# Retention head: the state update of the sample batches is rebuilt on row-tiled fp32 matmuls over the padded token layout

A Trainium2 kernel in Tile, reviewed for correctness before it was run.

## The reference

~~~python
import math
import jax, jax.numpy as jnp
from jax import lax
import numpy as np
D_MODEL = 2048
BATCH = 1
SEQ = 256
DEPTH = 1
DEC_BATCH = 8
DEC_SEQ = 8
PAST_LEN = 2048
PAGE_SIZE = 128
MIX_WIDTH = D_MODEL
RET_WIDTH = MIX_WIDTH // 2
CONV_WIDTH = MIX_WIDTH - RET_WIDTH
RET_HEADS = 8
RET_DIM = RET_WIDTH // RET_HEADS
RET_CHUNK = 128
CONV_K = 3
ROPE_BASE = 10000.0
N_MEM = 256
XA_HEADS = 4
XA_DIM = D_MODEL // XA_HEADS
D_FF = -(-8 * D_MODEL // (3 * 256)) * 256
IN_COLS = 4 * RET_WIDTH + 3 * CONV_WIDTH
RMS_EPS = 1e-6
GN_EPS = 1e-5
kernel_name = "hybrid_retention_shortconv_memxattn_step"
def rmsnorm(x, g):
    xf = x.astype(jnp.float32)
    y = xf * lax.rsqrt(jnp.mean(xf * xf, axis=-1, keepdims=True) + RMS_EPS)
    return (y * g.astype(jnp.float32)).astype(x.dtype)
def rotary(x, pos):
    half = x.shape[-1] // 2
    inv = ROPE_BASE ** (-jnp.arange(half, dtype=jnp.float32) / half)
    ang = pos.astype(jnp.float32)[:, None] * inv[None, :]
    cos = jnp.cos(ang)[None, :, None, :]
    sin = jnp.sin(ang)[None, :, None, :]
    x1, x2 = x[..., :half], x[..., half:]
    return jnp.concatenate([x1 * cos - x2 * sin, x1 * sin + x2 * cos], axis=-1)
def retention(q, k, v, s0):
    B, T, H, D = q.shape
    L = RET_CHUNK if T % RET_CHUNK == 0 else T
    n = T // L
    lg = jnp.log(1.0 - 2.0 ** (-5.0 - jnp.arange(H, dtype=jnp.float32)))
    idx = jnp.arange(L, dtype=jnp.float32)
    rel = idx[:, None] - idx[None, :]
    dmask = jnp.exp(jnp.where(rel[None] >= 0, rel[None] * lg[:, None, None], -jnp.inf))
    q_dec = jnp.exp((idx + 1.0)[:, None] * lg[None, :])
    k_dec = jnp.exp((L - 1.0 - idx)[:, None] * lg[None, :])
    chunk_dec = jnp.exp(L * lg)
    def to_chunks(t):
        return jnp.moveaxis(t.reshape(B, n, L, H, D), 1, 0)
    def step(s, inp):
        qc, kc, vc = inp
        scores = jnp.einsum('blhd,bmhd->bhlm', qc, kc) * dmask[None]
        inner = jnp.einsum('bhlm,bmhd->blhd', scores, vc)
        cross = jnp.einsum('blhd,bhde->blhe', qc, s) * q_dec[None, :, :, None]
        s_new = s * chunk_dec[None, :, None, None] + jnp.einsum(
            'blhd,blhe->bhde', kc * k_dec[None, :, :, None], vc)
        return s_new, inner + cross
    s_fin, out = lax.scan(step, s0, (to_chunks(q), to_chunks(k), to_chunks(v)))
    out = jnp.moveaxis(out, 0, 1).reshape(B, T, H, D)
    return out, s_fin
def mixer_sublayer(x, pos, s0, conv_buf, ln_g, w_in, conv_w, gn_g, w_out):
    B, T, _ = x.shape
    h = rmsnorm(x, ln_g)
    z = h @ w_in
    R, C = RET_WIDTH, CONV_WIDTH
    q, k, v, g, bg, cg, hin = jnp.split(
        z, [R, 2 * R, 3 * R, 4 * R, 4 * R + C, 4 * R + 2 * C], axis=-1)
    q = rotary(q.astype(jnp.float32).reshape(B, T, RET_HEADS, RET_DIM), pos)
    k = rotary(k.astype(jnp.float32).reshape(B, T, RET_HEADS, RET_DIM), pos) * (RET_DIM ** -0.5)
    v = v.astype(jnp.float32).reshape(B, T, RET_HEADS, RET_DIM)
    o, s_new = retention(q, k, v, s0.astype(jnp.float32))
    mu = jnp.mean(o, axis=-1, keepdims=True)
    var = jnp.mean(jnp.square(o - mu), axis=-1, keepdims=True)
    on = ((o - mu) * lax.rsqrt(var + GN_EPS)).reshape(B, T, R) * gn_g.astype(jnp.float32)
    ret_out = (jax.nn.silu(g.astype(jnp.float32)) * on).astype(x.dtype)
    u = cg * hin
    u_pad = jnp.concatenate([conv_buf.astype(u.dtype), u], axis=1)
    conv = (conv_w[0] * u_pad[:, :T] + conv_w[1] * u_pad[:, 1:T + 1]
            + conv_w[2] * u_pad[:, 2:T + 2])
    conv_out = bg * conv
    new_buf = u_pad[:, -(CONV_K - 1):]
    mix = jnp.concatenate([ret_out, conv_out], axis=-1) @ w_out
    return x + mix, s_new, new_buf
def memory_kv(mem, ln_mem_g, w_mk, w_mv):
    B, N, _ = mem.shape
    hm = rmsnorm(mem, ln_mem_g)
    mk = (hm @ w_mk).reshape(B, N, XA_HEADS, XA_DIM)
    mv = (hm @ w_mv).reshape(B, N, XA_HEADS, XA_DIM)
    return mk, mv
def memory_xattn_sublayer(x, ln_g, w_xq, w_xo, mk, mv):
    B, T, _ = x.shape
    h = rmsnorm(x, ln_g)
    q = (h @ w_xq).reshape(B, T, XA_HEADS, XA_DIM).astype(jnp.float32)
    s = jnp.einsum('bthd,bnhd->bhtn', q, mk.astype(jnp.float32)) * (XA_DIM ** -0.5)
    p = jax.nn.softmax(s, axis=-1)
    o = jnp.einsum('bhtn,bnhd->bthd', p, mv.astype(jnp.float32)).reshape(B, T, D_MODEL)
    return x + o.astype(x.dtype) @ w_xo
def ffn_sublayer(x, ln_g, w_gate, w_up, w_down):
    h = rmsnorm(x, ln_g)
    return x + (jax.nn.silu(h @ w_gate) * (h @ w_up)) @ w_down
def setup_inputs(seed: int = 0) -> dict:
    key = jax.random.key(seed)
    ks = jax.random.split(key, 24)
    f32 = jnp.float32
    def nrm(k, shape, scale=1.0):
        return jax.random.normal(k, shape, f32) * scale
    def gain(k, shape):
        return 1.0 + 0.05 * jax.random.normal(k, shape, f32)
    return {
        "x_prompt": nrm(ks[0], (BATCH, SEQ, D_MODEL)),
        "x_sample": nrm(ks[1], (DEC_BATCH, DEC_SEQ, D_MODEL)),
        "mem_prompt": nrm(ks[2], (BATCH, N_MEM, D_MODEL)),
        "state_ret": nrm(ks[3], (DEPTH, DEC_BATCH, RET_HEADS, RET_DIM, RET_DIM)),
        "state_conv": nrm(ks[4], (DEPTH, DEC_BATCH, CONV_K - 1, CONV_WIDTH)),
        "cache_mem_k": nrm(ks[5], (DEPTH, DEC_BATCH, N_MEM, XA_HEADS, XA_DIM)),
        "cache_mem_v": nrm(ks[6], (DEPTH, DEC_BATCH, N_MEM, XA_HEADS, XA_DIM)),
        "ln_mix_g": gain(ks[7], (DEPTH, D_MODEL)),
        "w_in": nrm(ks[8], (DEPTH, D_MODEL, IN_COLS), D_MODEL ** -0.5),
        "conv_w": nrm(ks[9], (DEPTH, CONV_K, CONV_WIDTH), CONV_K ** -0.5),
        "ret_gn_g": gain(ks[10], (DEPTH, RET_WIDTH)),
        "w_mix_out": nrm(ks[11], (DEPTH, MIX_WIDTH, D_MODEL), MIX_WIDTH ** -0.5),
        "ln_mem_g": gain(ks[12], (DEPTH, D_MODEL)),
        "ln_xa_g": gain(ks[13], (DEPTH, D_MODEL)),
        "w_xq": nrm(ks[14], (DEPTH, D_MODEL, D_MODEL), D_MODEL ** -0.5),
        "w_mk": nrm(ks[15], (DEPTH, D_MODEL, D_MODEL), D_MODEL ** -0.5),
        "w_mv": nrm(ks[16], (DEPTH, D_MODEL, D_MODEL), D_MODEL ** -0.5),
        "w_xo": nrm(ks[17], (DEPTH, D_MODEL, D_MODEL), D_MODEL ** -0.5),
        "ln_ffn_g": gain(ks[18], (DEPTH, D_MODEL)),
        "w_gate": nrm(ks[19], (DEPTH, D_MODEL, D_FF), D_MODEL ** -0.5),
        "w_up": nrm(ks[20], (DEPTH, D_MODEL, D_FF), D_MODEL ** -0.5),
        "w_down": nrm(ks[21], (DEPTH, D_FF, D_MODEL), D_FF ** -0.5),
        "final_g": gain(ks[22], (D_MODEL,)),
    }
def reference(x_prompt, x_sample, mem_prompt, state_ret, state_conv, cache_mem_k, cache_mem_v,
              ln_mix_g, w_in, conv_w, ret_gn_g, w_mix_out, ln_mem_g, ln_xa_g, w_xq, w_mk, w_mv,
              w_xo, ln_ffn_g, w_gate, w_up, w_down, final_g):
    Bp, Tp, _ = x_prompt.shape
    Bs, Ts, _ = x_sample.shape
    pos_p = jnp.arange(Tp, dtype=jnp.int32)
    pos_s = PAST_LEN + jnp.arange(Ts, dtype=jnp.int32)
    yp, ys = x_prompt, x_sample
    ret_p, ret_s, conv_p, conv_s, mk_p_all, mv_p_all = [], [], [], [], [], []
    for l in range(DEPTH):
        s0_p = jnp.zeros((Bp, RET_HEADS, RET_DIM, RET_DIM), jnp.float32)
        buf0_p = jnp.zeros((Bp, CONV_K - 1, CONV_WIDTH), x_prompt.dtype)
        yp, sp, cp = mixer_sublayer(yp, pos_p, s0_p, buf0_p, ln_mix_g[l], w_in[l], conv_w[l],
                                    ret_gn_g[l], w_mix_out[l])
        ys, ss, cs = mixer_sublayer(ys, pos_s, state_ret[l], state_conv[l], ln_mix_g[l], w_in[l],
                                    conv_w[l], ret_gn_g[l], w_mix_out[l])
        mk_p, mv_p = memory_kv(mem_prompt, ln_mem_g[l], w_mk[l], w_mv[l])
        yp = memory_xattn_sublayer(yp, ln_xa_g[l], w_xq[l], w_xo[l], mk_p, mv_p)
        ys = memory_xattn_sublayer(ys, ln_xa_g[l], w_xq[l], w_xo[l], cache_mem_k[l], cache_mem_v[l])
        yp = ffn_sublayer(yp, ln_ffn_g[l], w_gate[l], w_up[l], w_down[l])
        ys = ffn_sublayer(ys, ln_ffn_g[l], w_gate[l], w_up[l], w_down[l])
        ret_p.append(sp)
        ret_s.append(ss)
        conv_p.append(cp)
        conv_s.append(cs)
        mk_p_all.append(mk_p)
        mv_p_all.append(mv_p)
    y_prompt = rmsnorm(yp, final_g)
    y_sample = rmsnorm(ys, final_g)
    state_ret_prompt = jnp.stack(ret_p)
    state_ret_sample = jnp.stack(ret_s)
    state_conv_prompt = jnp.stack(conv_p)
    state_conv_sample = jnp.stack(conv_s)
    cache_mem_k_prompt = jnp.stack(mk_p_all)
    cache_mem_v_prompt = jnp.stack(mv_p_all)
    return (y_prompt, y_sample, state_ret_prompt, state_ret_sample, state_conv_prompt,
            state_conv_sample, cache_mem_k_prompt, cache_mem_v_prompt)
_drawn_inputs = setup_inputs
def setup_inputs(seed=0):
    import zlib
    import numpy as np
    out = dict(_drawn_inputs(seed))
    spreads = {}
    factors = {'ret_gn_g': 3.284, 'ln_xa_g': 8.0, 'ln_ffn_g': 2.779}
    for name, (base, spread) in spreads.items():
        noise = np.random.default_rng([zlib.crc32(name.encode()), seed]).standard_normal(out[name].shape)
        drawn = base * np.exp(spread * noise) if base else spread * noise
        out[name] = __import__('jax').numpy.asarray(drawn.astype(out[name].dtype))
    for name, factor in factors.items():
        out[name] = (out[name] * factor).astype(out[name].dtype)
    return out
~~~

## The kernel before

This version passed the check below.

Parts that the change does not touch are left out, as marked.

~~~python
from collections import deque
from contextlib import ExitStack
import numpy as np
import concourse.bass as bass
import concourse.tile as tile
from concourse import mybir
from concourse.masks import make_identity
from concourse._compat import with_exitstack
F32 = mybir.dt.float32
F32R = mybir.dt.float32r
AF = mybir.ActivationFunctionType
ALU = mybir.AluOpType
AX = mybir.AxisListType
ENG = mybir.EngineType
PSUM = bass.MemoryType.PSUM
P = 128
D = 2048
KT = D // P
TP = 256
NB, TS = 8, 8
T = TP + NB * TS
NM = 256
H, HD = 8, 128
RW = H * HD
XH, XD = 4, 512
DFF = 5632
PAST = 2048
EPS = 1e-6
GEPS = 1e-5
PADDED = 3 * P
PHASES = ((0, 8), (8, 7), (15, 7))
X_COLS = (256, 256, 512, 512, 512)
RATE_RET = 0.9
US_ROW, US_KV = 0.88, 1.36
KEY_STEP, VALUE_STEP, LANDED = (0.62, 0.70), (3.0, 3.6), 11.0
LN_MIX, LN_XA, LN_FFN, LN_OUT, GN_G, CONV_W = 0, 16, 32, 48, 64, 72
N_ROWS = 96
def decays():
    h = np.arange(H, dtype=np.float32)
    return np.log((1.0 - 2.0 ** (-5.0 - h)).astype(np.float32)).astype(np.float64)
def shape_constants():
    half = HD // 2
    inv = (10000.0 ** (-np.arange(half) / half)).astype(np.float32)
    pos = np.concatenate([np.arange(TP), np.tile(PAST + np.arange(TS), NB)]).astype(np.float32)
# ... lines 45 to 47 left out
    lg = decays()
    scale = HD ** -0.5
    i = np.arange(TP)
    rel = i[None, :] - i[:, None]
# ... lines 52 to 58 left out
    for h in range(H):
        g = lg[h]
        full = np.where(rel >= 0, np.exp(np.maximum(rel, 0) * g), 0.0) * scale
        ret[h, :, 0:256] = full[0:P]
        ret[h, :, 256:384] = full[P:, P:]
        ret[h, :, 384:512] = np.where(live_s, np.exp(np.maximum(rel_s, 0) * g), 0.0) * scale
        for p in range(2):
            mine = real & (b % 2 == p)
            ret[h, :, 512 + P * p:640 + P * p] = np.where(mine, np.exp((t + 1) * g), 0.0)[None, :]
            ret[h, :, 768 + p] = np.exp((TP - 1 - P * p - row) * g) * scale
        ret[h, :, 770] = np.exp((TS - 1 - t) * g) * scale
    own = np.stack([real & (b % 2 == p) for p in range(2)]
                   + [(row % 32 // TS == n) & (row < 96) for n in range(4)]
                   + [row % 32 == q for q in range(32)], 1)
    return rot.astype(np.float32), ret.astype(np.float32), own.astype(np.float32)
class Weights:
    def __init__(self, nc, raw_pool, part_pool, plan, folded, load_ahead, split_ahead):
# ... lines 76 to 84 left out
    def load_to(self, n):
        while self.loaded < min(n, len(self.plan)):
            w, k0, kc, c0, cc = self.plan[self.loaded]
            raw = self.raw_pool.tile([P, kc, cc], F32, tag="w_raw", name=f"w_raw{self.loaded}")
# ... lines 89 to 95 left out
    def split_to(self, n):
        while self.split < min(n, len(self.subs)):
# ... lines 98 to 101 left out
            hi = self.part_pool.tile([P, kc, cc], F32R, tag="w_hi", name=f"w_hi{self.split}")
            lo = self.part_pool.tile([P, kc, cc], F32R, tag="w_lo", name=f"w_lo{self.split}")
            self.nc.scalar.copy(out=hi, in_=src)
            self.nc.vector.tensor_tensor(out=lo, in0=src, in1=hi.bitcast(F32), op=ALU.subtract)
            self.parts[self.split] = (hi, lo)
            self.split += 1
    def next(self):
# ... lines 109 to 112 left out
        hi, lo = self.parts.pop(n)
        return self.plan[c][1] + s, kc, hi, lo
@with_exitstack
def step_kernel(ctx, tc, a, o):
    nc = tc.nc
    V, S, G, PE, DMA, OUT = nc.vector, nc.scalar, nc.gpsimd, nc.tensor, nc.sync, nc.gpsimd
    lg = decays()
    ctx.enter_context(tc.manual_schedule(engines={ENG.PE, ENG.Activation, ENG.DVE}))
    const = ctx.enter_context(tc.tile_pool(name="const", bufs=1))
    state = ctx.enter_context(tc.tile_pool(name="state", bufs=1))
    wraw = ctx.enter_context(tc.tile_pool(name="wraw", bufs=4))
    wpart = ctx.enter_context(tc.tile_pool(name="wpart", bufs=5))
    small = ctx.enter_context(tc.tile_pool(name="small", bufs=2))
    psacc = ctx.enter_context(tc.tile_pool(name="psacc", bufs=4, space=PSUM))
    psmix = ctx.enter_context(tc.tile_pool(name="psmix", bufs=4, space=PSUM))
    count = [0]
    def uid(s):
        count[0] += 1
        return f"{s}_{count[0]}"
    def acc_tile():
        return psacc.tile([P, 512], F32, tag="acc", name=uid("acc"))
    def mix_tile():
        return psmix.tile([P, 512], F32, tag="mix", name=uid("mix"))
# ... lines 136 to 202 left out
    ident = const.tile([P, P], F32, name="ident")
    make_identity(nc, ident)
    ones = const.tile([P, P], F32, name="ones")
    V.memset(ones, 1.0)
    mean_col = const.tile([P, 1], F32, name="mean_col")
    V.memset(mean_col, 1.0 / D)
    neg_half = const.tile([P, 4], F32, name="neg_half")
    V.memset(neg_half, -0.5)
    gains = const.tile([P, N_ROWS], F32, name="gains")
    own = const.tile([P, 38], F32, name="own")
    const.tile([P, 72], F32, name="fill_c")
    x_res = state.tile([P, KT, T], F32, name="x_res")
    a_hi = state.tile([P, KT, T], F32R, name="a_hi")
    a_lo = state.tile([P, KT, T], F32R, name="a_lo")
    def gain(base, k):
        return gains[:, base + k:base + k + 1]
    def split_gain(hi, lo, src, g):
        S.activation(out=hi, in_=src, func=AF.Copy, scale=g)
        V.scalar_tensor_tensor(out=lo, in0=src, scalar=g, in1=hi.bitcast(F32), op0=ALU.mult,
                               op1=ALU.subtract)
    def split(hi, lo, src):
        S.copy(out=hi, in_=src)
        V.tensor_tensor(out=lo, in0=src, in1=hi.bitcast(F32), op=ALU.subtract)
    def inv_root(out, var, eps):
        n = var.shape[-1]
        v = small.tile([P, n], F32, tag="inv_root", name=uid("inv_root"))
        V.tensor_scalar(out=v, in0=var, scalar1=eps, scalar2=None, op0=ALU.add)
        G.tensor_tensor(out=out, in0=v, in1=neg_half[:, 0:n], op=ALU.pow)
    def across(dst, cols, scale=None):
        diags = []
        for j in range(3):
            n = min(P, T - P * j)
            diag = small.tile([P, P], F32, tag="diag", name=uid("diag"), bufs=3)
            V.tensor_scalar(out=diag[:n, :n], in0=ident[:n, :n], scalar1=cols[:n, j:j + 1],
                            scalar2=scale, op0=ALU.mult, op1=ALU.bypass if scale is None else ALU.mult)
            diags.append(diag)
        yield
        ps = mix_tile()
        for j, diag in enumerate(diags):
            n = min(P, T - P * j)
            PE.matmul(ps[:, P * j:P * j + n], ones[:n, :], diag[:n, :n], start=True, stop=True)
        S.copy(out=dst, in_=ps[:, 0:T])
    def token_stats(*sqs):
        tops = [P, P, T - 2 * P]
        ps = [mix_tile() for _ in tops]
        for i, sq in enumerate(sqs):
            for j, n in enumerate(tops):
                PE.matmul(ps[j][:n, 0:1], sq[:, P * j:P * j + n], mean_col, start=(i == 0),
                          stop=(i == len(sqs) - 1))
        v = small.tile([P, 3], F32, tag="tok_v", name=uid("tok_v"))
# ... lines 253 to 256 left out
        r = small.tile([P, 3], F32, tag="tok_r", name=uid("tok_r"))
        G.tensor_tensor(out=r, in0=v, in1=neg_half[:, 0:3], op=ALU.pow)
        return r
    def add_square(sq, x, first):
        if first:
            S.activation(out=sq, in_=x, func=AF.Square)
        else:
            t = small.tile([P, T], F32, tag="sq_t", name=uid("sq_t"), bufs=1)
            S.activation(out=t, in_=x, func=AF.Square)
            G.tensor_tensor(out=sq, in0=sq, in1=t, op=ALU.add)
    r_tab = const.tile([P, T], F32, name="r_tab")
    sq_sum = const.tile([P, T], F32, name="sq_sum")
    mixer = ExitStack()
    mixc = mixer.enter_context(tc.tile_pool(name="mixc", bufs=1))
    r_sq = mixc.tile([P, T], F32, name="r_sq")
    rot_c = mixc.tile([P, T], F32, name="rot_c")
    rot_s = mixc.tile([P, T], F32, name="rot_s")
    conv0 = mixc.tile([P, 8, 2 * NB], F32, name="conv0")
    loading = ExitStack()
    ld = loading.enter_context(tc.tile_pool(name="ld", bufs=1, side="right"))
    rot = ld.tile([P, 2, T], F32, name="rot")
    conv_buf = ld.tile([2 * NB, RW], F32, name="conv_buf")
    ssq_x = ld.tile([P, 3, len(X_COLS)], F32, name="ssq_x")
    V.memset(ssq_x, 0.0)
    rows = [ld.tile([n, P], F32, name=f"rows{i}") for i, n in enumerate((KT, N_ROWS - KT))]
    DMA.dma_start(out=rows[0], in_=a["ln_mix_g"][0].rearrange("(r c) -> r c", c=P))
    for at, name in ((LN_XA, "ln_xa_g"), (LN_FFN, "ln_ffn_g"),
                     (LN_OUT, "final_g"), (GN_G, "ret_gn_g")):
        src = a[name] if name == "final_g" else a[name][0]
        n = src.shape[0] // P
        OUT.dma_start(out=rows[1][at - KT:at - KT + n, :], in_=src.rearrange("(r c) -> r c", c=P))
    OUT.dma_start(out=rows[1][CONV_W - KT:N_ROWS - KT, :],
                  in_=a["conv_w"][0].rearrange("k (r c) -> (k r) c", c=P))
    x_tok = []
    def load_x():
        c0, cc = sum(X_COLS[:len(x_tok)]), X_COLS[len(x_tok)]
        x = ld.tile([P, 3, cc], F32, name=uid("x_tok"))
# ... lines 294 to 306 left out
    DMA.dma_start(out=rot, in_=a["rot"])
    OUT.dma_start(out=own, in_=a["own"])
    DMA.dma_start(out=conv_buf, in_=a["state_conv"][0].rearrange("b k c -> (b k) c"))
    def put_gains(i):
        n0, n = (0, KT) if i == 0 else (KT, N_ROWS - KT)
        ps = mix_tile()
        PE.transpose(ps[:, 0:n], rows[i], ident[0:n, 0:n])
        V.tensor_copy(out=gains[:, n0:n0 + n], in_=ps[:, 0:n])
    def token_squares():
        for c, x in enumerate(x_tok):
            for j in range(3):
                n = min(P, T - P * j)
                junk = ld.tile([P, 512], F32, tag="junk", name=uid("junk"), bufs=2)
                S.activation(out=junk[:n, 0:X_COLS[c]], in_=x[:n, j, :], func=AF.Square,
                             accum_out=ssq_x[:n, j, c:c + 1])
                yield
    def token_tiles(k0):
# ... lines 324 to 327 left out
        for k in (k0, k0 + 1):
            at = P * k - c0
            ps = mix_tile()
            for j in range(3):
                n = min(P, T - P * j)
                PE.transpose(ps[:, P * j:P * j + n], x_tok[c][:n, j, at:at + P], ident[:n, :n])
            made.append(ps)
        for k, ps in zip((k0, k0 + 1), made):
            S.activation(out=a_hi[:, k, :], in_=ps[:, 0:T], func=AF.Copy, scale=gain(LN_MIX, k))
            V.scalar_tensor_tensor(out=a_lo[:, k, :], in0=ps[:, 0:T], scalar=gain(LN_MIX, k),
                                   in1=a_hi[:, k, :].bitcast(F32), op0=ALU.mult, op1=ALU.subtract)
        def keep():
            S.copy(out=x_res[:, k0, :], in_=made[0][:, 0:T])
            V.tensor_copy(out=x_res[:, k0 + 1, :], in_=made[1][:, 0:T])
        return keep
    def token_norms():
        for _ in range(3):
            yield
        s_x = ld.tile([P, 3], F32, name="s_x")
        V.tensor_reduce(out=s_x, in_=ssq_x, axis=AX.X, op=ALU.add)
        V.tensor_scalar(out=s_x, in0=s_x, scalar1=1.0 / D, scalar2=None, op0=ALU.mult)
        r_x = ld.tile([P, 3], F32, name="r_x")
# ... lines 350 to 356 left out
    def conv_start():
        put_gains(1)
        yield
        ps = mix_tile()
        for c in range(8):
            PE.transpose(ps[:, 16 * c:16 * c + 16], conv_buf[:, P * c:P * c + P],
                         ident[0:16, 0:16])
        V.tensor_copy(out=conv0, in_=ps[:, 0:P].rearrange("p (c n) -> p c n", n=16))
        yield
    def product(xh, xl, nk, rate, k_first=0):
        acc = [acc_tile() for _ in range(2)]
        continue_product(acc, xh, xl, nk, rate, 0, nk, k_first)
        return acc
    def continue_product(acc, xh, xl, nk, rate, k_from, k_to, k_first=0):
        done = k_from
        while done < k_to:
            k, kc, hi, lo = ws.next()
            for kk in range(kc):
                i = k - k_first + kk
                for j in range(2):
                    mm3(acc[j][:, 0:T], hi[:, kk, P * j:P * j + P], lo[:, kk, P * j:P * j + P],
                        xh[:, i, :], xl[:, i, :], i == 0, i == nk - 1)
            done += kc
            tick(rate)
            advance(kc * US_ROW)
    def real16(ap):
        return ap.rearrange("p (j r) -> p j r", r=32)[:, :, 0:16]
    def by16(ap):
        return ap.rearrange("p (j r) -> p j r", r=16)
    with tc.tile_pool(name="ret", bufs=2, reuse_waits="tile") as ret:
        def stacked(x, name):
            t = ret.tile([P, 2, P], F32, tag=name, name=uid(name), bufs=1)
            x = x[:, TP:PADDED].rearrange("p (j r) -> p j r", r=32)[:, :, 0:16]
            for g in range(2):
                G.tensor_copy(out=t[:, g, :].rearrange("p (c j r) -> p c j r", c=4, r=16),
                              in_=x[:, 2 * g:2 * g + 2, :].unsqueeze(1).to_broadcast([P, 4, 2, 16]))
            return t
        def retention_head(h, q, k, v, sg):
            cst = ret.tile([P, 771], F32, tag="ret_c", name=uid("ret_c"), bufs=1)
            DMA.dma_start(out=cst, in_=a["ret"][h])
            s0 = ret.tile([P, NB, HD], F32, tag="s0", name=uid("s0"), bufs=1)
            DMA.dma_start(out=s0, in_=a["state_ret"][0, :, h].rearrange("b d e -> d b e"))
            k4, v4 = stacked(k, "k4"), stacked(v, "v4")
            yield
            ps_k, ps_v, ps_s, ps_w = [mix_tile() for _ in range(4)]
            for i in range(2):
                PE.transpose(ps_k[:, P * i:P * i + P], k[:, P * i:P * i + P], ident)
                PE.transpose(ps_k[:, 256 + P * i:384 + P * i], k4[:, i, :], ident)
            for i in range(3):
                PE.transpose(ps_v[:, P * i:P * i + P], v[:, P * i:P * i + P], ident)
            for i in range(2):
                PE.transpose(ps_w[:, P * i:P * i + P], v4[:, i, :], ident)
            PE.matmul(ps_s[:, 0:256], k[:, 0:P], q[:, 0:256], start=True, stop=True)
            PE.matmul(ps_s[:, 256:384], k[:, P:256], q[:, P:256], start=True, stop=True)
            PE.matmul(ps_s[:, 384:512], k[:, 256:384], q[:, 256:384], start=True, stop=True)
            v_tok = ret.tile([P, 3, HD], F32, tag="v_tok", name=uid("v_tok"), bufs=1)
            S.copy(out=v_tok, in_=ps_v[:, 0:PADDED].rearrange("p (i e) -> p i e", e=HD))
            k_tok = ret.tile([P, 2, HD], F32, tag="k_tok", name=uid("k_tok"), bufs=1)
            for i in range(2):
                S.activation(out=k_tok[:, i, :], in_=ps_k[:, P * i:P * i + P], func=AF.Copy,
                             scale=cst[:, 768 + i:769 + i])
            k_st = ret.tile([P, 2, HD], F32R, tag="k_st", name=uid("k_st"), bufs=1)
            v_st = ret.tile([P, 2, HD], F32R, tag="v_st", name=uid("v_st"), bufs=1)
            kw, vw = (t.rearrange("p (g d) -> p g d", d=HD) for t in (ps_k[:, 256:512], ps_w[:, 0:256]))
            dec = cst[:, 770:771]
            S.activation(out=k_st, in_=kw, func=AF.Copy, scale=dec)
            S.copy(out=v_st, in_=vw)
            V.scalar_tensor_tensor(out=k_st[64:96], in0=kw[64:96], scalar=dec[64:96],
                                   in1=k_st[64:96].bitcast(F32), op0=ALU.mult, op1=ALU.subtract)
            V.tensor_tensor(out=v_st[32:64], in0=vw[32:64], in1=v_st[32:64].bitcast(F32),
                            op=ALU.subtract)
            sc = ret.tile([P, 512], F32, tag="sc", name=uid("sc"), bufs=1)
            V.tensor_tensor(out=sc, in0=ps_s, in1=cst[:, 0:512], op=ALU.mult)
            qm = ret.tile([P, 2, P], F32, tag="qm", name=uid("qm"), bufs=1)
            for p in range(2):
                V.tensor_tensor(out=qm[:, p, :], in0=q[:, 256:384],
                                in1=cst[:, 512 + P * p:640 + P * p], op=ALU.mult)
            yield
            yield
            ps_o = mix_tile()
            PE.matmul(ps_o[:, 0:P], sc[:, 0:P], v_tok[:, 0, :], start=True, stop=True)
            PE.matmul(ps_o[:, P:256], sc[:, P:256], v_tok[:, 0, :], start=True, stop=False)
            PE.matmul(ps_o[:, P:256], sc[:, 256:384], v_tok[:, 1, :], start=False, stop=True)
            PE.matmul(ps_o[:, 256:384], sc[:, 384:512], v_tok[:, 2, :], start=True, stop=False,
                      skip_group_check=True)
            for p in range(2):
                for j in range(4):
                    PE.matmul(ps_o[32 * j:32 * j + 32, 256:384], qm[:, p, 32 * j:32 * j + 32],
                              s0[:, 2 * j + p, :], start=False, stop=(p == 1),
                              tile_position=(0, 32 * j), skip_group_check=True)
            st = ret.tile([P, 3, 6], F32, tag="gn_st", name=uid("gn_st"), bufs=1)
            mv = ret.tile([P, 3, 2], F32, tag="gn_mv", name=uid("gn_mv"))
# ... lines 449 to 452 left out
            rs = ret.tile([P, 3], F32, tag="gn_rs", name=uid("gn_rs"))
            inv_root(rs, mv[:, :, 1], GEPS)
            on = ret.tile([P, 3, HD], F32, tag="on", name=uid("on"), bufs=1)
            for i in range(3):
                V.tensor_scalar(out=on[:, i, :], in0=ps_o[:, P * i:P * i + P],
                                scalar1=mv[:, i, 0:1], scalar2=rs[:, i:i + 1],
                                op0=ALU.subtract, op1=ALU.mult)
            yield
            yield
            ps_p = mix_tile()
            PE.matmul(ps_p[:, 0:HD], k_tok[:, 0, :], v_tok[:, 0, :], start=True, stop=False)
            PE.matmul(ps_p[:, 0:HD], k_tok[:, 1, :], v_tok[:, 1, :], start=False, stop=True)
            sp = ret.tile([P, HD], F32, tag="sp", name=uid("sp"), bufs=1)
            S.copy(out=sp, in_=ps_p[:, 0:HD])
            OUT.dma_start(out=o["ret_p"][0, 0, h], in_=sp)
            ps_t = mix_tile()
            for i in range(3):
                PE.transpose(ps_t[:, P * i:P * i + P], on[:, i, :], ident)
            r = ret.tile([P, T], F32, tag="mixed", name=uid("mixed"))
            V.scalar_tensor_tensor(out=r[:, 0:TP], in0=ps_t[:, 0:TP], scalar=gain(GN_G, h),
                                   in1=sg[:, 0:TP], op0=ALU.mult, op1=ALU.mult)
            V.scalar_tensor_tensor(out=by16(r[:, TP:T]), in0=real16(ps_t[:, TP:PADDED]),
                                   scalar=gain(GN_G, h), in1=by16(sg[:, TP:T]), op0=ALU.mult,
                                   op1=ALU.mult)
            split(b_hi[:, h, :], b_lo[:, h, :], r)
            yield
            sn = ret.tile([P, NB, HD], F32, tag="sn", name=uid("sn"), bufs=1)
            for g in range(2):
                v_own = ret.tile([P, 4, HD], F32R, tag="v_own", name=uid("v_own"), bufs=1)
                V.tensor_tensor(out=v_own, in0=v_st.bitcast(F32)[:, g:g + 1, :].to_broadcast([P, 4, HD]),
                                in1=own[:, 2:6].unsqueeze(2).to_broadcast([P, 4, HD]), op=ALU.mult)
                yield
                yield
                ps_n = mix_tile()
                PE.matmul(ps_n, k_st[:, g, :], v_own.rearrange("p n e -> p (n e)"), start=True,
                          stop=True)
                V.scalar_tensor_tensor(out=sn[:, 4 * g:4 * g + 4, :], in0=s0[:, 4 * g:4 * g + 4, :],
                                       scalar=float(np.exp(TS * lg[h])),
                                       in1=ps_n.rearrange("p (n e) -> p n e", e=HD), op0=ALU.mult,
                                       op1=ALU.add)
            OUT.dma_start(out=o["ret_s"][0, :, h].rearrange("b d e -> d b e"), in_=sn)
            yield
        def rotated(acc, name):
            made, out = [], []
            for ps in acc:
                sw = ret.tile([P, T], F32, tag="sw", name=uid("sw"))
                S.copy(out=sw[0:64, :], in_=ps[64:P, 0:T])
                S.copy(out=sw[64:P, :], in_=ps[0:64, 0:T])
                t1 = ret.tile([P, T], F32, tag="t1", name=uid("t1"))
                V.tensor_tensor(out=t1, in0=ps[:, 0:T], in1=rot_c, op=ALU.mult)
                G.tensor_tensor(out=sw, in0=sw, in1=rot_s, op=ALU.mult)
                r = ret.tile([P, PADDED], F32, tag=name, name=uid(name), bufs=4)
                G.memset(r[:, TP:PADDED], 0.0)
                made.append((r, t1, sw))
                out.append(r)
            def sums():
                yield
                for r, t1, sw in made:
                    V.tensor_tensor(out=r[:, 0:TP], in0=t1[:, 0:TP], in1=sw[:, 0:TP], op=ALU.add)
                    V.tensor_tensor(out=real16(r[:, TP:PADDED]), in0=by16(t1[:, TP:T]),
                                    in1=by16(sw[:, TP:T]), op=ALU.add)
                yield
            background.appendleft(sums())
            return out
        def first_product(acc):
            ps = mix_tile()
            for _ in range(6):
                PE.matmul(ps[:, 0:P], ones, ones, start=True, stop=True)
            S.copy(out=gains[:, 0:1], in_=ones[:, 0:1])
            put_gains(0)
            ws.split_ahead = 1
# ... lines 524 to 537 left out
        for pair in range(4):
# ... lines 539 to 552 left out
            for ps in product(a_hi, a_lo, KT, RATE_RET):
                r = ret.tile([P, PADDED], F32, tag="v", name=uid("v"), bufs=4)
                G.memset(r[:, TP:PADDED], 0.0)
                V.tensor_tensor(out=r[:, 0:TP], in0=ps[:, 0:TP], in1=r_tab[:, 0:TP], op=ALU.mult)
                V.tensor_tensor(out=real16(r[:, TP:PADDED]), in0=by16(ps[:, TP:T]),
                                in1=by16(r_tab[:, TP:T]), op=ALU.mult)
                v.append(r)
            for ps in product(a_hi, a_lo, KT, RATE_RET):
                r = ret.tile([P, T], F32, tag="sg", name=uid("sg"), bufs=4)
                V.tensor_tensor(out=r, in0=ps[:, 0:T], in1=r_tab, op=ALU.mult)
                S.activation(out=r, in_=r, func=AF.Silu)
                sg.append(r)
            drain()
            if pair == 0:
                loading.close()
                hold_b = ctx.enter_context(tc.tile_pool(name="hold_b", bufs=1, side="right",
                                                        reuse_waits="tile"))
                b_hi = hold_b.tile([P, KT, T], F32R, name="b_hi")
                b_lo = hold_b.tile([P, KT, T], F32R, name="b_lo")
                hold_b.tile([P, 8], F32, name="fill_b")
# ... lines 573 to 576 left out
        def tail_of(c, u):
            ends = ret.tile([P, 18], F32, tag="ends", name=uid("ends"))
# ... lines 579 to 582 left out
            yield
            ps = mix_tile()
            PE.transpose(ps[0:18, 0:P], ends, ident)
            tail = ret.tile([18, P], F32, tag="tail", name=uid("tail"))
            S.copy(out=tail, in_=ps[0:18, 0:P])
            cs = slice(P * c, P * c + P)
            OUT.dma_start(out=o["conv_p"][0, 0, :, cs], in_=tail[0:2, :])
            OUT.dma_start(out=o["conv_s"][0].rearrange("b k c -> (b k) c")[:, cs],
# ... lines 591 to 604 left out
        for pair in range(4):
            cg = []
            for ps in product(a_hi, a_lo, KT, 1.0):
                r = ret.tile([P, T], F32, tag="sg", name=uid("cg"), bufs=4)
# ... lines 609 to 611 left out
            for i, ps in enumerate(product(a_hi, a_lo, KT, 1.0)):
                c = 2 * pair + i
                u = ret.tile([P, n_u], F32, tag="u", name=uid("u"))
# ... lines 615 to 624 left out
                r = ret.tile([P, T], F32, tag="q", name=uid("cv"), bufs=4)
# ... lines 626 to 628 left out
            for i, ps in enumerate(product(a_hi, a_lo, KT, 1.0)):
                r = ret.tile([P, T], F32, tag="mixed", name=uid("mixed"))
# ... lines 631 to 634 left out
    def residual(g, acc, base, hi, lo):
        for i, ps in enumerate(acc):
            m = 2 * g + i
            V.tensor_tensor(out=x_res[:, m, :], in0=x_res[:, m, :], in1=ps[:, 0:T], op=ALU.add)
            if base is not None:
                split_gain(hi[:, m, :], lo[:, m, :], x_res[:, m, :], gain(base, m))
                add_square(sq_sum, x_res[:, m, :], m == 0)
    def norm_table(scale=None):
        for _ in range(3):
            yield
        r = token_stats(sq_sum)
        for _ in range(2):
            yield
        yield from across(r_tab, r, scale)
        yield
    with tc.tile_pool(name="att", bufs=1, reuse_waits="tile") as att:
        q_p = att.tile([P, KT - 4, TP], F32, name="q_p")
        q_s = att.tile([P, KT, 80], F32, name="q_s")
        G.memset(q_s[:, :, 64:80], 0.0)
        pts = att.tile([P, 2, 2, P], F32, name="pts")
        r_mem = att.tile([P, 2], F32, name="r_mem")
        ssq_mem = att.tile([P, 2, 4], F32, name="ssq_mem")
# ... lines 657 to 659 left out
        def slot():
            return att.tile([P, 1024], F32, tag="slot", name=uid("slot"), bufs=9)
        def misc_tile():
            return att.tile([P, 512], F32, tag="misc", name=uid("misc"), bufs=2)
        def q_room(i):
            return q_p[:, 4 * i:4 * i + 4, :].rearrange("p k t -> p (k t)")
        g_mem = att.tile([P, KT], F32, name="g_mem")
        DMA.dma_start(out=g_mem, in_=a["ln_mem_g"][0].rearrange("(p k) -> p k", p=P))
# ... lines 668 to 695 left out
        def fetch_memory(i):
            t = slot().rearrange("p (n c) -> p n c", n=2)
            for n in range(2):
                at = 64 * i + 32 * n
                OUT.dma_start(out=t[:, n, :], in_=a["mem_prompt"][0, at:at + 32, :]
                              .rearrange("q (d c) -> d q c", d=4))
            return t
        xq_begun, xq_done, heads_ready = [], [], [0]
        def memories():
# ... lines 705 to 712 left out
            for i, t in enumerate(raw):
# ... lines 714 to 716 left out
                for n in range(2):
                    yield 2.0
                    S.activation(out=misc_tile(), in_=t[:, n, :], func=AF.Square,
                                 accum_out=ssq_mem[:, i // 2, 2 * (i % 2) + n:2 * (i % 2) + n + 1])
                used[0] -= i < 3
                yield 4.0
                V.tensor_tensor(out=kt, in0=kt, in1=g_mem.unsqueeze(1).unsqueeze(3)
                                .to_broadcast([P, 2, KT, 32]), op=ALU.mult)
                turned.append(kt)
                yield 4.0
            ps = mix_tile()
            for n in range(4):
                PE.matmul(ps[32 * n:32 * n + 32, 0:2], own[:, 6:38], ssq_mem[:, :, n], start=True,
                          stop=True, tile_position=(0, 32 * n), skip_group_check=True)
            s_mem = att.tile([P, 2], F32, name="s_mem")
            V.tensor_scalar(out=s_mem, in0=ps[:, 0:2], scalar1=1.0 / D, scalar2=None, op0=ALU.mult)
# ... lines 733 to 743 left out
        def transposes(kv):
            ps = mix_tile()
            for d in range(2):
                for n in range(2):
                    PE.transpose(ps[:, NM * d + P * n:NM * d + P * n + P],
                                 kv[:, n, P * d:P * d + P], ident)
            return ps
        def exponents(ps, tag):
            sv = ps.rearrange("p (t n) -> p t n", n=NM)
            mx = att.tile([P, 2], F32, tag="mx" + tag, name=uid("mx"))
            V.tensor_reduce(out=mx, in_=sv, axis=AX.X, op=ALU.max, negate=True)
            e = misc_tile().rearrange("p (t n) -> p t n", n=NM)
            sm = att.tile([P, 2], F32, tag="sm" + tag, name=uid("sm"))
            for i in range(2):
                S.activation(out=e[:, i, :], in_=sv[:, i, :], func=AF.Exp, bias=mx[:, i:i + 1],
                             scale=1.0, accum_out=sm[:, i:i + 1])
            rc = att.tile([P, 2], F32, tag="rc" + tag, name=uid("rc"))
            V.reciprocal(out=rc, in_=sm)
            return e, rc
        def part(ap, r, p):
            return ap.rearrange("p (j r) -> p j r", r=r)[:, :, 8 * p:8 * p + 8]
        def turn_keys():
            kts = []
            for _ in range(4):
# ... lines 768 to 772 left out
                yield 2.4
            return kts
        def sample_scores(h, ss, p, kts):
            for d in range(4):
                for j in range(4):
                    PE.matmul(ss[32 * j:32 * j + 32, NM * p:NM * p + NM]
                              .rearrange("q (n c) -> q n c", c=32),
                              q_s[:, 4 * h + d, 16 * j:16 * j + 32], kts[j][:, :, d, :],
                              start=(d == 0), stop=(d == 3), tile_position=(0, 32 * j),
                              skip_group_check=True)
        def samples():
            for h in range(XH):
                ss = None
                for p in range(2):
                    kts = yield from turn_keys()
                    while heads_ready[0] <= h:
                        yield 1.0
                    ss = ss or mix_tile()
                    sample_scores(h, ss, p, kts)
                    used[0] -= 4
                    yield 1.0
                e, rc = exponents(ss, "s")
                V.tensor_tensor(out=rc, in0=rc, in1=own[:, 0:2], op=ALU.mult)
                V.tensor_scalar(out=e[:, 0, :], in0=e[:, 0, :], scalar1=rc[:, 0:1], scalar2=None,
                                op0=ALU.mult)
                V.scalar_tensor_tensor(out=e[:, 0, :], in0=e[:, 1, :], scalar=rc[:, 1:2],
                                       in1=e[:, 0, :], op0=ALU.mult, op1=ALU.add)
                yield 6.0
                ps = mix_tile()
                for n in range(2):
                    PE.transpose(ps[:, P * n:P * n + P], e[:, 0, P * n:P * n + P], ident)
                for p in range(2):
                    for n in range(2):
# ... lines 806 to 809 left out
                for p in range(2):
# ... lines 811 to 813 left out
                    while clock[0] < vs[3][1] + LANDED:
                        yield 0.5
                    os = os or mix_tile()
                    for n in range(2):
                        for j in range(4):
                            PE.matmul(os[32 * j:32 * j + 32, :], pts[:, n, p, 32 * j:32 * j + 32],
                                      vs[j][0][:, n, :], start=(p == 0 and n == 0),
                                      stop=(p == 1 and n == 1), tile_position=(0, 32 * j),
                                      skip_group_check=True)
                        yield 1.0
                    used[0] -= 4
                osb = misc_tile()
                S.copy(out=osb, in_=os)
                yield 2.0
                if xq_done:
# ... lines 829 to 832 left out
        def sample_outputs(h, osb):
            ps = mix_tile()
            for d in range(4):
                PE.transpose(ps[:, P * d:P * d + P], osb[:, P * d:P * d + P], ident)
            for d in range(4):
                m = 4 * h + d
# ... lines 839 to 841 left out
        def prompt_scores(h, kp):
# ... lines 843 to 850 left out
            yield 4.0
            ps = mix_tile()
            for t in range(2):
                ts = slice(P * t, P * t + P)
                for d in range(4):
                    mm3(ps[:, NM * t:NM * t + NM], q_hi[:, d, ts], q_lo[:, d, ts], k_hi[:, d, :],
# ... lines 857 to 861 left out
            yield 4.0
            ps = mix_tile()
            for n in range(2):
                for t in range(2):
                    PE.transpose(ps[:, TP * n + P * t:TP * n + P * t + P],
                                 e[:, t, P * n:P * n + P], ident)
            pt = [t[:, 4 * h + 2:4 * h + 4, 0:TP] for t in (a_hi, a_lo)]
            split(pt[0], pt[1], ps.rearrange("p (n t) -> p n t", t=TP))
            prompt_pt[h] = pt
            yield 1.0
        def prompt_values(h, vp):
# ... lines 873 to 876 left out
            for dd in range(2):
                ps = mix_tile()
                for d in range(2):
                    at = slice(P * (2 * dd + d), P * (2 * dd + d) + P)
                    for n in range(2):
                        mm3(ps[:, TP * d:TP * d + TP], v_hi[:, n, at], v_lo[:, n, at],
# ... lines 883 to 915 left out
        for h in range(XH):
            for dst, prompt_part in ((o["mk"], prompt_scores), (o["mv"], prompt_values)):
# ... lines 918 to 924 left out
                kv = att.tile([P, 2, XD], F32, tag="kv", name=uid("kv"), bufs=1)
# ... lines 926 to 939 left out
    with tc.tile_pool(name="ffn", bufs=2, reuse_waits="tile") as ffn:
        y = ffn.tile([P, 3, D], F32, name="y", bufs=1)
        for n, (p0, npair) in enumerate(PHASES):
            last = n == len(PHASES) - 1
            for pair in range(npair):
                gate = []
                for ps in product(b_hi, b_lo, KT, 1.0):
                    g = ffn.tile([P, T], F32, tag="gate", name=uid("gate"), bufs=4)
                    V.tensor_tensor(out=g, in0=ps[:, 0:T], in1=r_tab, op=ALU.mult)
                    s = ffn.tile([P, T], F32, tag="silu", name=uid("silu"), bufs=4)
# ... lines 950 to 956 left out
            for g in range(8):
# ... lines 958 to 963 left out
                for m in ms:
                    if g < 7:
                        add_square(sq_sum, x_res[:, m, :], m == 0)
                    else:
                        sqs.append(ffn.tile([P, T], F32, tag="gate", name=uid("sq"), bufs=4))
# ... lines 969 to 974 left out
                xg = [ffn.tile([P, T], F32, tag="xg", name=uid("xg")) for _ in ms]
# ... lines 976 to 999 left out
_INS = ["x_prompt", "x_sample", "mem_prompt", "state_ret", "state_conv", "cache_mem_k",
# ... lines 1001 to 1003 left out
_OUTS = [
# ... lines 1005 to 1008 left out
def kernel(**inputs):
# ... lines 1010 to 1015 left out
    for name, v in given.items():
        arrays[f"in_{name}_dram"] = v
        ins[name] = nc.dram_tensor(f"in_{name}_dram", v.shape, mybir.dt.from_np(v.dtype),
                                   kind="ExternalInput").ap()
    for name, shape in _OUTS:
        outs[name] = nc.dram_tensor(f"out_{name}_dram", shape, F32, kind="ExternalOutput").ap()
# ... lines 1022 to 1026 left out
~~~

## The change

The change simplifies how each retention head updates the eight sample states. The third padded 128-token block of k is now transposed and decayed like the two prompt blocks, and v is masked into two parity copies. Four 32-row matmuls, one per row group, then yield two batch states each. This drops the GpSimd stacking copies, four PE transposes, the float32r high/low split and the two-step masked product, and keeps the update in plain fp32.

~~~diff
--- before.py
+++ after.py
@@ -383,49 +383,32 @@
         return ap.rearrange("p (j r) -> p j r", r=32)[:, :, 0:16]
     def by16(ap):
         return ap.rearrange("p (j r) -> p j r", r=16)
     with tc.tile_pool(name="ret", bufs=2, reuse_waits="tile") as ret:
-        def stacked(x, name):
-            t = ret.tile([P, 2, P], F32, tag=name, name=uid(name), bufs=1)
-            x = x[:, TP:PADDED].rearrange("p (j r) -> p j r", r=32)[:, :, 0:16]
-            for g in range(2):
-                G.tensor_copy(out=t[:, g, :].rearrange("p (c j r) -> p c j r", c=4, r=16),
-                              in_=x[:, 2 * g:2 * g + 2, :].unsqueeze(1).to_broadcast([P, 4, 2, 16]))
-            return t
         def retention_head(h, q, k, v, sg):
             cst = ret.tile([P, 771], F32, tag="ret_c", name=uid("ret_c"), bufs=1)
             DMA.dma_start(out=cst, in_=a["ret"][h])
             s0 = ret.tile([P, NB, HD], F32, tag="s0", name=uid("s0"), bufs=1)
             DMA.dma_start(out=s0, in_=a["state_ret"][0, :, h].rearrange("b d e -> d b e"))
-            k4, v4 = stacked(k, "k4"), stacked(v, "v4")
-            yield
-            ps_k, ps_v, ps_s, ps_w = [mix_tile() for _ in range(4)]
-            for i in range(2):
+            yield
+            ps_k, ps_v, ps_s = [mix_tile() for _ in range(3)]
+            for i in range(3):
                 PE.transpose(ps_k[:, P * i:P * i + P], k[:, P * i:P * i + P], ident)
-                PE.transpose(ps_k[:, 256 + P * i:384 + P * i], k4[:, i, :], ident)
             for i in range(3):
                 PE.transpose(ps_v[:, P * i:P * i + P], v[:, P * i:P * i + P], ident)
-            for i in range(2):
-                PE.transpose(ps_w[:, P * i:P * i + P], v4[:, i, :], ident)
             PE.matmul(ps_s[:, 0:256], k[:, 0:P], q[:, 0:256], start=True, stop=True)
             PE.matmul(ps_s[:, 256:384], k[:, P:256], q[:, P:256], start=True, stop=True)
             PE.matmul(ps_s[:, 384:512], k[:, 256:384], q[:, 256:384], start=True, stop=True)
             v_tok = ret.tile([P, 3, HD], F32, tag="v_tok", name=uid("v_tok"), bufs=1)
             S.copy(out=v_tok, in_=ps_v[:, 0:PADDED].rearrange("p (i e) -> p i e", e=HD))
-            k_tok = ret.tile([P, 2, HD], F32, tag="k_tok", name=uid("k_tok"), bufs=1)
-            for i in range(2):
+            k_tok = ret.tile([P, 3, HD], F32, tag="k_tok", name=uid("k_tok"), bufs=1)
+            for i in range(3):
                 S.activation(out=k_tok[:, i, :], in_=ps_k[:, P * i:P * i + P], func=AF.Copy,
                              scale=cst[:, 768 + i:769 + i])
-            k_st = ret.tile([P, 2, HD], F32R, tag="k_st", name=uid("k_st"), bufs=1)
-            v_st = ret.tile([P, 2, HD], F32R, tag="v_st", name=uid("v_st"), bufs=1)
-            kw, vw = (t.rearrange("p (g d) -> p g d", d=HD) for t in (ps_k[:, 256:512], ps_w[:, 0:256]))
-            dec = cst[:, 770:771]
-            S.activation(out=k_st, in_=kw, func=AF.Copy, scale=dec)
-            S.copy(out=v_st, in_=vw)
-            V.scalar_tensor_tensor(out=k_st[64:96], in0=kw[64:96], scalar=dec[64:96],
-                                   in1=k_st[64:96].bitcast(F32), op0=ALU.mult, op1=ALU.subtract)
-            V.tensor_tensor(out=v_st[32:64], in0=vw[32:64], in1=v_st[32:64].bitcast(F32),
-                            op=ALU.subtract)
+            v_own = ret.tile([P, 2, HD], F32, tag="v_own", name=uid("v_own"), bufs=1)
+            for p in range(2):
+                S.activation(out=v_own[:, p, :], in_=ps_v[:, 256:384], func=AF.Copy,
+                             scale=own[:, p:p + 1])
             sc = ret.tile([P, 512], F32, tag="sc", name=uid("sc"), bufs=1)
             V.tensor_tensor(out=sc, in0=ps_s, in1=cst[:, 0:512], op=ALU.mult)
             qm = ret.tile([P, 2, P], F32, tag="qm", name=uid("qm"), bufs=1)
             for p in range(2):
@@ -476,20 +459,18 @@
                                    op1=ALU.mult)
             split(b_hi[:, h, :], b_lo[:, h, :], r)
             yield
             sn = ret.tile([P, NB, HD], F32, tag="sn", name=uid("sn"), bufs=1)
+            ps_n = [mix_tile() for _ in range(2)]
+            for j in range(4):
+                rows = slice(32 * j, 32 * j + 32)
+                PE.matmul(ps_n[j // 2][:, 256 * (j % 2):256 * (j % 2) + 256], k_tok[rows, 2, :],
+                          v_own[rows].rearrange("p n e -> p (n e)"), start=True, stop=True,
+                          tile_position=(32 * j, 0), skip_group_check=True)
             for g in range(2):
-                v_own = ret.tile([P, 4, HD], F32R, tag="v_own", name=uid("v_own"), bufs=1)
-                V.tensor_tensor(out=v_own, in0=v_st.bitcast(F32)[:, g:g + 1, :].to_broadcast([P, 4, HD]),
-                                in1=own[:, 2:6].unsqueeze(2).to_broadcast([P, 4, HD]), op=ALU.mult)
-                yield
-                yield
-                ps_n = mix_tile()
-                PE.matmul(ps_n, k_st[:, g, :], v_own.rearrange("p n e -> p (n e)"), start=True,
-                          stop=True)
                 V.scalar_tensor_tensor(out=sn[:, 4 * g:4 * g + 4, :], in0=s0[:, 4 * g:4 * g + 4, :],
                                        scalar=float(np.exp(TS * lg[h])),
-                                       in1=ps_n.rearrange("p (n e) -> p n e", e=HD), op0=ALU.mult,
+                                       in1=ps_n[g].rearrange("p (n e) -> p n e", e=HD), op0=ALU.mult,
                                        op1=ALU.add)
             OUT.dma_start(out=o["ret_s"][0, :, h].rearrange("b d e -> d b e"), in_=sn)
             yield
         def rotated(acc, name):
~~~

## The check

The check is the build for the chip, then a run in the instruction-level simulator with its race detector on. The run must end, and the outputs must be finite and agree with the reference within bounds. The ways it can end:

A. it passes
B. a data race: two accesses to the same memory (SBUF, PSUM or DRAM) that nothing orders, a PSUM bank conflict among them
C. a semaphore race: a wait that different increments can meet, or an increment or clear that is not ordered with a wait and can change what the wait sees
D. deadlock or hang: instructions wait on each other for ever, whether the build finds the cycle, the simulator stops, or the run times out
E. NaN or inf turns up in an output or on the way
F. wrong values: finite, but they differ from the reference by more than the check allows
G. a read of memory that was never written or still holds another tile's data, or an access out of bounds
H. the build refuses the kernel: no space, an operand or instruction that the hardware rules do not allow, or a check of the builder such as low-precision accumulation
I. the chip stops the program with an error

## The review, before the run

**Index map.** Row group `j` holds padded rows 32j to 32j+31, with batches 2j and 2j+1 in the first sixteen. `own[:, p]` is `real & (b % 2 == p)`, so `v_own[rows]` as `p (n e)` is batch 2j in columns 0–127 and batch 2j+1 in 128–255. The output is `ps_n[j // 2][:, 256 * (j % 2):...]`. Batch 2j+p therefore lands in slot 2(j%2)+p of tile j//2, which is `sn[:, 4g + 2(j%2) + p]`. This agrees for all eight batches.

**Decay.** `cst[:, 768 + i:769 + i]` for i=2 reads column 770, `exp((TS - 1 - t) * g) * scale`, inside the 771 columns. Its `t` goes by row. The old stacked rows (32c+16j+r) and the new rows (32j+r) have the same value modulo 8. The definition of `t` is in omitted lines, but its use in the q-decay columns fits the padded layout.

**Uninitialised reads.** The third transpose reads `k[:, 256:384]` in full. `G.memset(r[:, TP:PADDED], 0.0)` precedes the `real16` write in both k and v, and `ps_s[:, 384:512]` already read all of k's block. Padding rows are therefore finite zeros. `ps_k` is written in columns 0–383 and read only there.

**PSUM slots.** The first stage holds three mix tiles instead of four, all read before the next yield. The last stage holds two, written and read with no yield between. `psmix` has four slots, and every reader that frees one precedes the next allocation in program order. No new cycle appears under the manual schedule.

**Single-buffer tiles.** `k_tok` and `v_own` now live from the first stage to the last. `s0` already lived that long with `bufs=1`, so heads must already run one after another. Removing four yields only ends a head sooner. `sn`, its output DMA and the reuse wait are unchanged.

**SBUF.** k4, v4, k_st and v_st free 4096 bytes per partition and v_own shrinks by 1024. k_tok grows by 512. The net is 4608 bytes less.

**Written bits.** j=1 with `start=True` clears the bits that j=0 set in the same bank, but not its data. Nothing accumulates afterwards. `ps_s` already relies on this with three starts in one bank.

**Shapes and names.** `lhsT` is [32,128], `rhs` is [32,256] and the output is [128,256] in one bank. `tile_position=(32 * j, 0)` matches the operands' start partition and the output's partition 0. The local `rows` hides the outer list only inside `retention_head`, while `put_gains` keeps its own closure. `own` columns 2–5 become unused, which does no harm.

**Numerics.** Full fp32 replaces a three-term float32r product, so accuracy does not fall.

**Least trusted place.** j=0 and j=1 are different row tiles that write all four quadrants of the same bank, `ps_n[0]`. j=2 and j=3 do the same in `ps_n[1]`. The Trainium skill's page "PSUM — Partial Sum Buffer" says different row tiles must not write one bank at the same time, and reports a collision error on silicon for such pairs. The columns are disjoint, but the rule goes by bank and quadrant. No line of this kernel puts a wait between the two matmuls.

Two things decide it. Tile tracks same-bank pairs within a PSUM tensor, and both matmuls sit on one in-order PE queue. A detector that treats PE instructions as ordered sees no race, while one that models row-tile concurrency would report a bank conflict. The existing column tiles `(0, 32 * j)` do not settle this, because they write different quadrants. With four banks for the four tiles the question would not arise.

All other suspicions close on a line of code. The more likely outcome in the simulator is a clean run, with the bank conflict as the main alternative.

A 63, B 20, C 1, D 2, E 1, F 4, G 2, H 5, I 2.

Forecast: A

## The result

The version failed with a data race.

~~~text
PsumBankConflict: PSUM bank conflict (core 0): PE WRITE(mix_93_1175) and the earlier PE WRITE(mix_93_1175) both use PSUM bank 5, partitions 0-31, and nothing orders them: the earlier instruction is PE instruction #574 and engine PE is only synchronized with PE instructions through #532. PSUM collision: two Tensor Engine matmuls from different row tiles (stationary operands at SBUF partitions 0 and 32, tiling mode 32x128) write the same PSUM bank quadrant (partitions 0-127 and 0-127) without ordering. The PE array runs different row tiles of one tiling mode concurrently; on trn2 this is NRT error 1004 (PSUM_COLLISION) at 4 or more fp32 columns per matmul and silently wrong sums at 1-2 columns. Order the two with a semaphore wait, or put them on different banks. (neuron-cc's scheduler fences such pairs, in a pass concourse does not run; Tile serializes the accesses to each PSUM bank.)
Prior Instruction I-1177 :  PE Matmult out=[dt.float32@mix_93_1175_set:[[512, 128], [1, 256]]] in=[dt.float32@v_own_79_1036_set:[[256, 32], [1, 256]], dt.float32@k_tok_78_1032_set+256:[[384, 32], [1, 128]]] start_tensor_calc=True stop_tensor_calc=True tile_size=(32, 128) tile_position=(0, 0) 
Current Instruction I-1178 :  PE Matmult out=[dt.float32@mix_93_1175_set+256:[[512, 128], [1, 256]]] in=[dt.float32@v_own_79_1036_set+8192:[[256, 32], [1, 256]], dt.float32@k_tok_78_1032_set+12544:[[384, 32], [1, 128]]] start_tensor_calc=True stop_tensor_calc=True tile_size=(32, 128) tile_position=(32, 0)  update:S[PE_49]+=2
~~~

## The repair

A later version passed the same check. Against the failing version:

~~~diff
--- before.py
+++ after.py
@@ -454,29 +454,29 @@
             r = ret.tile([P, T], F32, tag="mixed", name=uid("mixed"))
             V.scalar_tensor_tensor(out=r[:, 0:TP], in0=ps_t[:, 0:TP], scalar=gain(GN_G, h),
                                    in1=sg[:, 0:TP], op0=ALU.mult, op1=ALU.mult)
             V.scalar_tensor_tensor(out=by16(r[:, TP:T]), in0=real16(ps_t[:, TP:PADDED]),
                                    scalar=gain(GN_G, h), in1=by16(sg[:, TP:T]), op0=ALU.mult,
                                    op1=ALU.mult)
             split(b_hi[:, h, :], b_lo[:, h, :], r)
             yield
             sn = ret.tile([P, NB, HD], F32, tag="sn", name=uid("sn"), bufs=1)
-            ps_n = [mix_tile() for _ in range(2)]
+            ps_n = [mix_tile() for _ in range(4)]
             for j in range(4):
                 rows = slice(32 * j, 32 * j + 32)
-                PE.matmul(ps_n[j // 2][:, 256 * (j % 2):256 * (j % 2) + 256], k_tok[rows, 2, :],
+                PE.matmul(ps_n[j][:, 0:256], k_tok[rows, 2, :],
                           v_own[rows].rearrange("p n e -> p (n e)"), start=True, stop=True,
                           tile_position=(32 * j, 0), skip_group_check=True)
-            for g in range(2):
-                V.scalar_tensor_tensor(out=sn[:, 4 * g:4 * g + 4, :], in0=s0[:, 4 * g:4 * g + 4, :],
+            for j in range(4):
+                V.scalar_tensor_tensor(out=sn[:, 2 * j:2 * j + 2, :], in0=s0[:, 2 * j:2 * j + 2, :],
                                        scalar=float(np.exp(TS * lg[h])),
-                                       in1=ps_n[g].rearrange("p (n e) -> p n e", e=HD), op0=ALU.mult,
-                                       op1=ALU.add)
+                                       in1=ps_n[j][:, 0:256].rearrange("p (n e) -> p n e", e=HD),
+                                       op0=ALU.mult, op1=ALU.add)
             OUT.dma_start(out=o["ret_s"][0, :, h].rearrange("b d e -> d b e"), in_=sn)
             yield
         def rotated(acc, name):
             made, out = [], []
             for ps in acc:
                 sw = ret.tile([P, T], F32, tag="sw", name=uid("sw"))
                 S.copy(out=sw[0:64, :], in_=ps[64:P, 0:T])
                 S.copy(out=sw[64:P, :], in_=ps[0:64, 0:T])
                 t1 = ret.tile([P, T], F32, tag="t1", name=uid("t1"))
~~~

## Why

The fault is the addressing of the new state update:

`ps_n = [mix_tile() for _ in range(2)]`
`PE.matmul(ps_n[j // 2][:, 256 * (j % 2):256 * (j % 2) + 256], k_tok[rows, 2, :],`
`tile_position=(32 * j, 0), skip_group_check=True)`

Each trip contracts over 32 partitions, so the four matmuls are four row tiles of the PE array. Each writes all 128 output partitions. A mix tile is `[P, 512]` in fp32, which is 2 KiB per partition, one PSUM bank. Since 0 // 2 and 1 // 2 are both 0, trips 0 and 1 write the same bank, in columns 0–255 and 256–511. Trips 2 and 3 share the other bank in the same way.

The message can be counted back to the trips. The earlier instruction reads `v_own` at offset 0 and `k_tok` at +256, with `tile_position=(0, 0)`. The later one reads `v_own` at +8192, which is 32 × 256, and `k_tok` at +12544, which is 32 × 384 + 256. Its output is at +256 and its position is `(32, 0)`. These are j=0 and j=1 of one head, the same `mix_93_1175` in bank 5.

The detector says PE is synchronized with its own instructions only through #532, while the earlier matmul is #574. The later instruction is printed with an increment of `PE_49` and no wait. Program order on the PE queue is therefore not accepted as an order between row tiles. Disjoint columns do not help, because the rule goes by bank and quadrant.

The version before did not meet this rule here. It used `PE.matmul(ps_n, k_st[:, g, :], ...)`, a full 128-row matmul per group, each into its own tile. The other tiled matmuls shown use `tile_position=(0, 32 * j)` or `(0, 32 * n)` and write the matching 32 output partitions. These are column tiles on different quadrants.

Two lines of the repair remove the fault: `ps_n = [mix_tile() for _ in range(4)]` and `PE.matmul(ps_n[j][:, 0:256], ...)`. `psmix` has four slots of one bank each, so four tiles held together occupy four banks and each row tile has its own. That is a cure and not a silencing: the row tiles may still overlap, but no two touch one bank. The new read loop, with `sn[:, 2 * j:2 * j + 2, :]` and `ps_n[j][:, 0:256]`, follows from the layout; batch 2j+p still lands in `sn` slot 2j+p.

The repair leaves the third transpose of k, the three-block `k_tok`, the `v_own` masks, the start and stop flags and `skip_group_check=True` as they were, and that version passed. They have nothing to do with the fault. The repaired run also shows that holding all four `psmix` slots causes no deadlock here.

The message reports the j=0 and j=1 pair alone. That j=2 and j=3 share a bank follows from the same arithmetic; a report on them is not shown. The message also offers a semaphore wait between the two matmuls; that form was not run. The message says Tile serializes the accesses to each PSUM bank, yet this pair was unordered. Whether the `manual_schedule` that covers PE is the reason is not settled.

## On a chip

Yes: the Trainium skill's page "PSUM — Partial Sum Buffer" reports that two TensorE writes from different row tiles of one tiling mode into one bank and quadrant raise a collision, error 1004, at four or more fp32 columns per matmul, and these write 256. The tool message says the same. Whether the stored values would also be wrong at this width is not shown, and nothing here was run on a chip.

## The review in hindsight

The review named the cause as its least trusted place, with the right pair of trips, the right bank and even the cure ("With four banks for the four tiles the question would not arise"). It still chose A, at 63 against 20 for B.

The step that went wrong is "Tile tracks same-bank pairs within a PSUM tensor, and both matmuls sit on one in-order PE queue." It let this stand as a possible ordering. The paragraph before it had already cited the rule that different row tiles must not write one bank at the same time, and had found that "No line of this kernel puts a wait between the two matmuls." The rule exists because one PE queue does not keep row tiles apart, so the in-order queue could not be the answer to it. The first half, Tile's tracking, put no wait between this pair, as the message shows.

The code was enough to see the conflict: `ps_n[j // 2]` gives 0 for j=0 and j=1, `tile_position=(32 * j, 0)` makes them different row tiles, and the output covers all partitions. The printed code does not show whether Tile would add a wait between two PE instructions. With a race detector in the check, a known conflict resting on that open question should have weighed far more in the forecast.

The other findings, on the batch map, the decay column, the memset padding and the SBUF count, were sound; the repair leaves the k and v preparation as it was.

## What to carry to other kernels

When a change splits one matmul into row tiles, with `tile_position=(32 * j, 0)`, list the PSUM bank of each tile's output: every row tile needs its own bank, or a wait or an explicit drain between those that share one. Disjoint columns and the order of issue on the PE queue do not separate them. Column tiles are different, because they write different quadrants; the Trainium skill's page "TensorE: Matmul & The Clock Gate" gives the layout for both together as one bank per row tile and one partition slice per column tile.
